# A change to a kernel

A Trainium2 kernel in Tile for eight cores. Each change is traced through the code before it is run; then its result is given, and at the end why.

## The inputs

From the reference program:

~~~python
D_MODEL = 2048
BATCH = 1
SEQ = 256
DEPTH = 2
N_META = 16
BLOCK = 128
META_PAD = BLOCK - N_META
SB_HEADS = 8
SB_HEAD_DIM = 128
SB_W = SB_HEADS * SB_HEAD_DIM
MLA_HEADS = 8
Q_LORA = 512
KV_LORA = 256
NOPE_DIM = 128
ROPE_DIM = 64
V_DIM = 128
MLA_W = MLA_HEADS * V_DIM
ROPE_THETA = 10000.0
D_FF = 5632
CONV_W = 3
EPS = 1e-6
IN_WIDTHS = (SB_W, SB_W, SB_W, Q_LORA, KV_LORA, ROPE_DIM, D_MODEL, D_MODEL)
D_IN = SB_W * 3 + Q_LORA + KV_LORA + ROPE_DIM + 2 * D_MODEL
kernel_name = "hybrid_stickbreak_mla_convglu"
_drawn_inputs = setup_float32
def setup_float32(seed: int = 0) -> dict:
    key = jax.random.key(0)
    ks = jax.random.split(key, 20)
    f32 = jnp.float32
    def nrm(k, shape, scale):
        return jax.random.normal(k, shape, f32) * scale
    def gain(k, shape):
        return 1.0 + 0.02 * jax.random.normal(k, shape, f32)
    return {
        "x": nrm(ks[0], (BATCH, SEQ, D_MODEL), 1.0),
        "meta_tokens": nrm(ks[1], (N_META, D_MODEL), 1.0),
        "norm_mix": gain(ks[2], (DEPTH, D_MODEL)),
        "w_in": nrm(ks[3], (DEPTH, D_MODEL, D_IN), D_MODEL ** -0.5),
        "q_norm": gain(ks[4], (DEPTH, Q_LORA)),
        "w_uq": nrm(ks[5], (DEPTH, Q_LORA, MLA_HEADS * (NOPE_DIM + ROPE_DIM)), Q_LORA ** -0.5),
        "kv_norm": gain(ks[6], (DEPTH, KV_LORA)),
        "w_ukv": nrm(ks[7], (DEPTH, KV_LORA, MLA_HEADS * (NOPE_DIM + V_DIM)), KV_LORA ** -0.5),
        "w_sb_out": nrm(ks[8], (DEPTH, SB_W, D_MODEL), SB_W ** -0.5),
        "w_mla_out": nrm(ks[9], (DEPTH, MLA_W, D_MODEL), MLA_W ** -0.5),
        "w_o": nrm(ks[10], (DEPTH, D_MODEL, D_MODEL), D_MODEL ** -0.5),
        "norm_ffn": gain(ks[11], (DEPTH, D_MODEL)),
        "w_up": nrm(ks[12], (DEPTH, D_MODEL, 2 * D_FF), D_MODEL ** -0.5),
        "conv_w": nrm(ks[13], (DEPTH, CONV_W, 2 * D_FF), CONV_W ** -0.5),
        "conv_b": nrm(ks[14], (DEPTH, 2 * D_FF), 0.02),
        "w_down": nrm(ks[15], (DEPTH, D_FF, D_MODEL), D_FF ** -0.5),
        "final_norm": gain(ks[16], (D_MODEL,)),
    }
def setup_float32(seed=0):
    import zlib
    import numpy as np
    out = dict(_drawn_inputs(seed))
    spreads = {}
    factors = {'norm_mix': 4.095,
     'q_norm': 8.0,
     'kv_norm': 8.0,
     'norm_ffn': 2.799,
     'conv_b': 2.814,
     'final_norm': 2.895}
    for name, (base, spread) in spreads.items():
        noise = np.random.default_rng([zlib.crc32(name.encode()), seed]).standard_normal(out[name].shape)
        drawn = base * np.exp(spread * noise) if base else spread * noise
        out[name] = __import__('jax').numpy.asarray(drawn.astype(out[name].dtype))
    for name, factor in factors.items():
        out[name] = (out[name] * factor).astype(out[name].dtype)
    return out
def setup_inputs():
    return {k: jnp.asarray(v).astype(jnp.bfloat16) for k, v in setup_float32(0).items()}
~~~

## The kernel

This version passes the check below.

~~~python
import numpy as np
import ml_dtypes
import concourse.bass as bass
from concourse import mybir
BF = mybir.dt.bfloat16
HF = mybir.dt.float16
F32 = mybir.dt.float32
ACT = mybir.ActivationFunctionType
ALU = mybir.AluOpType
AX = mybir.AxisListType
A8 = ("core_a", "core_b", "hbm")
G8 = [list(range(8))]
EPS = 1e-6
T = 272
META = 16
TT = [(0, 16), (16, 144), (144, 272)]
CHUNKS = [(0, 144), (144, 272)]
FF = 704
NEG = -1e30
def input_shard_spec():
    return {
        "norm_ffn": (None, A8),
        "final_norm": (A8,),
        "w_uq": (None, None, A8),
        "w_ukv": (None, None, A8),
        "w_sb_out": (None, None, A8),
        "w_mla_out": (None, None, A8),
        "w_o": (None, None, A8),
        "w_down": (None, None, A8),
    }
def _consts():
    bf = ml_dtypes.bfloat16
    k = np.arange(128)
    ident = np.eye(128)
    perm = np.zeros((128, 128))
    for m in range(64):
        perm[m, m] = 1
    for m in range(64, 96):
        perm[m - 32, m] = 1
    for m in range(96, 128):
        perm[m - 96, m] = 1
    dup = (k[:, None] % 64 == k[None, :] % 64).astype(float)
    ntri = -(k[:, None] >= k[None, :]).astype(float)
    negsb = np.where(k[:, None] < k[None, :], 0.0, NEG)
    negml = np.where(k[None, :] <= k[:, None], 0.0, NEG)
    cb = np.concatenate([ident, perm, dup, ntri, negsb, negml], axis=1).astype(bf)
    half = 32
    freqs = (10000.0 ** (-np.arange(half, dtype=np.float32) / half)).astype(np.float32)
    ang = np.arange(T, dtype=np.float32)[:, None] * freqs[None, :]
    c, s = np.cos(ang).T, np.sin(ang).T
    tb = np.concatenate([c, c, -s, s], axis=0).astype(np.float32)
    return cb, tb
def kernel(tc, ins, outs):
    nc = tc.nc
    V, S, PE, GP, SP = nc.vector, nc.scalar, nc.tensor, nc.gpsimd, nc.sync
    out = outs[0]
    pid = SP.partition_id()
    cb_np, tb_np = _consts()
    cb_d = nc.inline_tensor(cb_np, name="cbtab")
    tb_d = nc.inline_tensor(tb_np, name="tbtab")
    par = np.arange(16)[:, None] % 2
    sel_d = nc.inline_tensor(np.concatenate([np.repeat(par == 0, 128, 1), np.repeat(par == 1, 128, 1)], 1).astype(np.float32), name="seltab")
    S.preload_act_table_set("natural_log_exp_and_others")
    from contextlib import ExitStack
    with ExitStack() as es:
        cp = es.enter_context(tc.sbuf_pool(name="cst", bufs=1))
        wp = es.enter_context(tc.sbuf_pool(name="wts", bufs=1))
        ap1 = es.enter_context(tc.sbuf_pool(name="act1", bufs=1))
        wk = es.enter_context(tc.sbuf_pool(name="work", bufs=2))
        pm = es.enter_context(tc.psum_pool(name="pm", bufs=5))
        pz = es.enter_context(tc.psum_pool(name="pz", bufs=3))
        def psum(name, dt=F32, pool=None):
            return (pool or pm).tile([128, 512] if dt == F32 else [128, 1024], dt, name=name, tag="z" if pool is pz else "b")
        SYNC = mybir.DependencyInfo(mybir.DependencyClass.Sync, mybir.DependencyReason.DATA)
        DEPTH = 3
        hist = []
        hold = []
        def ld(out_, in_):
            d = SP.dma_start(out=out_, in_=in_)
            if hold:
                tc.add_manual_dep(d.ins, hold.pop().ins.name, SYNC, reason="load behind an exchange")
            if len(hist) >= DEPTH:
                tc.add_manual_dep(d.ins, hist[-DEPTH].ins.name, SYNC, reason="load depth")
            hist.append(d)
            if small:
                small.pop(0)()
            return d
        small = []
        def tmpf(name, n):
            return wk.tile([128, n], F32, name=name, tag="tf", bufs=7)
        def tmpb(name, n, p=128):
            return wk.tile([p, n], HF, name=name, tag="tbf", bufs=12)
        W = [dict(), dict()]
        cb = cp.tile([128, 768], BF, name="cb")
        S.dma_start(out=cb[:, 0:128], in_=cb_d[:, 0:128])
        gm = cp.tile([16, 128], BF, name="gm")
        SP.dma_start(out=gm[:], in_=ins["norm_mix"][0].rearrange("(a p) -> a p", p=128))
        gl = cp.tile([32, 128], BF, name="gl")
        V.memset(gl[:], 1.0)
        xtok = []
        def load_x(i):
            ts, te = TT[i]
            t_ = wp.tile([128, 8, 256], BF, name=f"xtok{i}", tag=f"wd{i}")
            v_ = t_[0:te - ts].rearrange("p a b -> p (a b)")
            SP.dma_start(out=v_, in_=ins["meta_tokens"][:, :] if i == 0 else ins["x"][0, ts - META:te - META, :])
            xtok.append(v_)
        load_x(0)
        load_x(1)
        def load_gl():
            for l in range(2):
                SP.dma_start(out=gl[16 + 2 * l:18 + 2 * l, :], in_=ins["norm_mix"][l, bass.ds(pid * 256, 256)].rearrange("(a p) -> a p", p=128))
                S.dma_start(out=gl[20 + 2 * l:22 + 2 * l, :], in_=ins["norm_ffn"][l].rearrange("(a p) -> a p", p=128))
                SP.dma_start(out=gl[26 + l:27 + l, 0:64], in_=ins["q_norm"][l:l + 1, bass.ds(pid * 64, 64)])
                SP.dma_start(out=gl[26 + l:27 + l, 64:96], in_=ins["kv_norm"][l:l + 1, bass.ds(pid * 32, 32)])
        S.dma_start(out=cb[:, 128:768], in_=cb_d[:, 128:768])
        S.dma_start(out=gl[24:26, :], in_=ins["final_norm"][:].rearrange("(a p) -> a p", p=128))
        ident, perm, dup, ntri, negsb, negml = [cb[:, 128 * i:128 * i + 128] for i in range(6)]
        cf = cp.tile([128, 256], F32, name="cf")
        V.tensor_copy(out=cf[:], in_=cb[:, 256:512])
        dupf, ntrif = cf[:, 0:128], cf[:, 128:256]
        idh = cp.tile([128, 128], HF, name="idh")
        V.tensor_copy(out=idh[:], in_=ident)
        tb = cp.tile([128, T], F32, name="tb")
        S.dma_start(out=tb[:], in_=tb_d[:, :])
        nonesf = cp.tile([128, 128], F32, name="nonesf")
        V.memset(nonesf[:], -1.0)
        sel2 = cp.tile([128, 2], BF, name="sel2")
        V.memset(sel2[:], 0.0)
        V.memset(sel2[0:64, 0:1], 1.0 / 512)
        V.memset(sel2[64:96, 1:2], 1.0 / 256)
        nones = cp.tile([128, 128], BF, name="nones")
        V.memset(nones[:], -1.0)
        o2048 = cp.tile([128, 128], BF, name="o2048")
        V.memset(o2048[:], 1.0 / 2048)
        onesf = cp.tile([128, 128], F32, name="onesf")
        V.memset(onesf[:], 1.0)
        epst = cp.tile([128, 1], F32, name="epst")
        V.memset(epst[:], EPS)
        sel16 = cp.tile([16, 2, 128], F32, name="sel16")
        S.dma_start(out=sel16[:].rearrange("p a b -> p (a b)"), in_=sel_d[:, :])
        pgm = psum("pgm", BF)
        PE.transpose(pgm[:, 0:16], gm[:], ident[0:16, 0:16])
        gmix = cp.tile([128, 16], F32, name="gmix")
        V.tensor_copy(out=gmix[:], in_=pgm[:, 0:16])
        gall = cp.tile([128, 32], F32, name="gall")
        def trans_gl():
            pgl = psum("pgl", BF)
            PE.transpose(pgl[:, 0:32], gl[:], ident[0:32, 0:32])
            V.tensor_copy(out=gall[:], in_=pgl[:, 0:32])
        def load_c(l):
            src = ins["w_in"][l].rearrange("(k p) c -> p k c", p=128)
            wc = wp.tile([128, 16, 104], BF, name=f"wc{l}", tag="wc")
            ld(wc[:, :, 0:64], src[:, :, bass.ds(pid * 64 + 3072, 64)])
            ld(wc[:, :, 64:96], src[:, :, bass.ds(pid * 32 + 3584, 32)])
            ld(wc[:, :, 96:104], src[:, :, bass.ds(pid * 8 + 3840, 8)])
            W[l]["c"] = wc
        def load_qkv(l):
            src = ins["w_in"][l].rearrange("(k p) c -> p k c", p=128)
            for i, n in enumerate("qkv"):
                w = wp.tile([128, 16, 128], BF, name=f"w{n}{l}", tag=f"w{n}")
                for hf in range(2):
                    ld(w[:, 8 * hf:8 * hf + 8], src[:, 8 * hf:8 * hf + 8, bass.ds(pid * 128 + 1024 * i, 128)])
                W[l][n] = w
        def load_gate(l):
            src = ins["w_in"][l].rearrange("(k p) c -> p k c", p=128)
            for i in range(2):
                w = wp.tile([128, 16, 256], BF, name=f"wg{i}{l}", tag=f"wg{i}")
                for hf in range(2):
                    ld(w[:, 8 * hf:8 * hf + 8], src[:, 8 * hf:8 * hf + 8, bass.ds(pid * 256 + 3904 + 2048 * i, 256)])
                W[l][f"g{i}"] = w
        def load_lora(l):
            uq = wp.tile([128, 4, 256], BF, name=f"uq{l}", tag="uq")
            ukv = wp.tile([128, 2, 256], BF, name=f"ukv{l}", tag="ukv")
            wu = ins["w_uq"][l].rearrange("(q a) c -> q a c", a=4)
            ld(uq[:, :, 0:192], wu)
            SP.dma_start(out=uq[:, :, 192:224], in_=wu[:, :, 160:192])
            SP.dma_start(out=uq[:, :, 224:256], in_=wu[:, :, 128:160])
            ld(ukv[:], ins["w_ukv"][l].rearrange("(q a) c -> q a c", a=2))
            W[l]["uq"], W[l]["ukv"] = uq, ukv
        def load_br(l):
            for n, key in (("sb", "w_sb_out"), ("ml", "w_mla_out")):
                w = wp.tile([128, 8, 256], BF, name=f"w{n}{l}", tag=f"w{n}")
                ld(w[:], ins[key][l].rearrange("(k p) c -> p k c", p=128))
                W[l][n] = w
        def load_wo(l):
            w = wp.tile([128, 16, 256], BF, name=f"wo{l}", tag="wo")
            src = ins["w_o"][l].rearrange("(k p) c -> p k c", p=128)
            for hf in range(2):
                ld(w[:, 8 * hf:8 * hf + 8], src[:, 8 * hf:8 * hf + 8])
            W[l]["o"] = w
        def up_off(jj):
            return 640 if jj == 10 else (jj % 2) * 768 + 128 * (jj // 2)
        def cwi(jj, t):
            i = 40 + t if jj == 10 else 20 * (jj % 2) + 5 * t + jj // 2
            return slice(i, i + 1)
        SEG = ((0, 704, 0), (704, 64, 5632 + 640), (768, 640, 5632))
        def load_cw(l):
            cw4 = wk.tile([44, 128], BF, name=f"cw4{l}", tag="cw4", bufs=2)
            def put(dst, src):
                small.append(lambda: SP.dma_start(out=dst, in_=src))
            for o, b in ((0, 0), (20, 5632)):
                put(cw4[o:o + 15, :], ins["conv_w"][l][:, bass.ds(pid * FF + b, 640)].rearrange("t (j f) -> t j f", f=128))
                put(cw4[o + 15:o + 20, :], ins["conv_b"][l, bass.ds(pid * FF + b, 640)].rearrange("(j f) -> j f", f=128))
            for o, b in ((0, 640), (64, 5632 + 640)):
                put(cw4[40:43, o:o + 64], ins["conv_w"][l][:, bass.ds(pid * FF + b, 64)])
                put(cw4[43:44, o:o + 64], ins["conv_b"][l:l + 1, bass.ds(pid * FF + b, 64)])
            W[l]["cw4"] = cw4
        def trans_cw(l):
            pc = psum(f"pcw{l}", BF)
            PE.transpose(pc[:, 0:44], W[l]["cw4"][:], ident[0:44, 0:44])
            cw = wk.tile([128, 44], F32, name=f"cw{l}", tag="cw", bufs=1)
            V.tensor_copy(out=cw[:, 0:20], in_=pc[:, 0:20])
            V.tensor_scalar(cw[:, 20:40], pc[:, 20:40], 0.5, None, ALU.mult)
            V.tensor_copy(out=cw[0:64, 40:44], in_=pc[0:64, 40:44])
            V.tensor_scalar(cw[64:128, 40:44], pc[64:128, 40:44], 0.5, None, ALU.mult)
            W[l]["cw"] = cw
        def load_up(l):
            ups = []
            src = ins["w_up"][l].rearrange("(k p) c -> p k c", p=128)
            for q in range(4):
                w = wp.tile([128, 4, 2 * FF], BF, name=f"wup{q}{l}", tag=f"wup{q}")
                for o, n_, b in SEG:
                    ld(w[:, :, o:o + n_], src[:, 4 * q:4 * q + 4, bass.ds(pid * FF + b, n_)])
                ups.append(w)
            W[l]["up"] = ups
        def load_down(l):
            dn = []
            src = ins["w_down"][l].rearrange("(r f) c -> f r c", r=8)
            for j in range(5):
                w = wp.tile([128, 8, 256], BF, name=f"wd{j}{l}", tag=f"wd{j}")
                ld(w[:], src[128 * j:128 * j + 128])
                dn.append(w)
            w = wp.tile([128, 4, 256], BF, name=f"wd5{l}", tag="wd5")
            ld(w[:], ins["w_down"][l].rearrange("(r f) c -> r f c", r=8)[:, 640:704].rearrange("r (p a) c -> r p a c", a=4))
            dn.append(w)
            W[l]["dn"] = dn
        h = ap1.tile([128, 2, T], F32, name="hres")
        xu = ap1.tile([128, 11, T + 2], HF, name="xu")
        V.memset(xu[:, :, 0:2], 0.0)
        NC = [ce - cs for cs, ce in CHUNKS]
        hgt = [ap1.tile([128, 16 * NC[c] + 16], HF, name=f"hg{c}", tag=f"hg{c}") for c in range(2)]
        sst = [ap1.tile([128, NC[c]], F32, name=f"ss{c}", tag=f"ss{c}") for c in range(2)]
        for s_ in sst:
            V.memset(s_[:], 0.0)
        def hgv(c, n):
            return hgt[c][:, 0:16 * n].rearrange("p (r a t) -> p r a t", r=8, a=2)
        ext = [ap1.tile([128, 32 * NC[c]], HF, name=f"ex{c}", tag=f"ex{c}") for c in range(2)]
        u4t = [ap1.tile([128, 12 * NC[c]], HF, name=f"u4{c}", tag=f"u4{c}") for c in range(2)]
        def exv(t, c, o, r, n):
            return t[c][:, o * n:(o + r) * n].rearrange("p (r t) -> p r t", r=r)
        def osb(c, n):
            return exv(ext, c, 0, 8, n)
        def oml(c, n):
            return exv(ext, c, 8, 8, n)
        def mrg(c, n):
            return ext[c][:, 16 * n:32 * n].rearrange("p (r a t) -> p r a t", r=8, a=2)
        def ub(c, j, n):
            return exv(ext, c, 8 * j, 8, n) if j < 4 else exv(u4t, c, 8 * (j - 4), 8 if j == 4 else 4, n)
        finbuf = [hgt[c][:, 0:8 * 258].rearrange("p (r f) -> p r f", r=8) for c in range(2)]
        cqb = [ap1.tile([128, 2, 4, NC[c]], HF, name=f"cq{c}") for c in range(2)]
        ckb = [ap1.tile([128, 2, 2, NC[c]], HF, name=f"ck{c}") for c in range(2)]
        krb = [ap1.tile([64, 2, NC[c]], HF, name=f"kr{c}") for c in range(2)]
        cst = [ap1.tile([16, NC[c]], F32, name=f"cst{c}") for c in range(2)]
        shared = [t[:] for t in hgt + sst + ext + u4t + cqb + ckb + krb + cst]
        def send_h(c, gi, cs, ce):
            n = ce - cs
            hg = wk.tile([128, 2, n], HF, name="hgs", tag="hgs")
            for a in range(2):
                V.tensor_scalar(hg[:, a, :], h[:, a, cs:ce], gall[:, 16 + 2 * gi + a:17 + 2 * gi + a], None, ALU.mult)
            bcast(hgv(c, n), hg[:], "R p a t -> S p R a t")
            sq = wk.tile([128, 2, n], BF, name="sqs", tag="sqs")
            S.activation(sq[:], h[:, :, cs:ce], ACT.Square)
            return sq
        def send_ss(c, sq):
            n = sq.shape[2]
            ps = psum("pssq")
            for a in range(2):
                PE.matmul(ps[:, 0:n], lhsT=o2048[:], rhs=sq[:, a, :], start=a == 0, stop=a == 1)
            row = wk.tile([1, n], F32, name="ssrow", tag="ssrow", bufs=1)
            S.copy(row[:], ps[0:1, 0:n])
            bcast(sst[c][0:8, 0:n], row[:], "R p t -> S (R p) t")
        def rstd_from(ps, n, tag):
            ln = tmpf("lnt", n)
            S.activation(ln[:], ps, ACT.Ln, bias=epst[:])
            rs = wk.tile([128, n], F32, name=f"rs{tag}", tag=f"rs{tag}", bufs=2)
            S.activation(rs[:], ln[:], ACT.Exp, scale=-0.5)
            return rs
        def get_rstd(c, n, tag):
            ps = psum("prs")
            PE.matmul(ps[:, 0:n], lhsT=onesf[:], rhs=sst[c][:, 0:n], start=True, stop=True)
            return rstd_from(ps[:, 0:n], n, tag)
        def logsig(x, n, np_):
            na = tmpb("lsa", n, 128)
            V.scalar_tensor_tensor(na[:np_], x, -1.0, x, ALU.mult, ALU.min)
            e = tmpf("lse", n)
            S.activation(e[:np_], na[:np_], ACT.Exp)
            ln = tmpf("lsl", n)
            S.activation(ln[:np_], e[:np_], ACT.Ln, bias=1.0)
            ls = tmpf("lss", n)
            V.scalar_tensor_tensor(ls[:np_], x, 0.0, ln[:np_], ALU.min, ALU.subtract)
            return ls
        load_c(0)
        load_x(2)
        load_gl()
        load_qkv(0)
        lo = wp.tile([128, 4, 2 * FF], HF, name="hlo", tag="wup3")
        lov = [lo[:].rearrange("p a b -> p (a b)")[:, 16 * cs:16 * ce].rearrange("p (k t) -> p k t", k=16) for cs, ce in CHUNKS]
        xsl = wp.tile([128, 8, 256], BF, name="xsl", tag="wd4")
        ld(xsl[0:16, 0, :], ins["meta_tokens"][:, bass.ds(pid * 256, 256)])
        ld(xsl[:, 1:3, :], ins["x"][0, :, bass.ds(pid * 256, 256)].rearrange("(b p) c -> p b c", p=128))
        load_lora(0)
        load_gate(0)
        load_br(0)
        load_cw(0)
        load_cw(1)
        load_wo(0)
        cc = es.enter_context(tc.collective(replica_groups=G8, shared_outs=shared, sems=88))
        nsem = [0]
        def bcast(dst, src, pat, sizes=None):
            s_ = cc.sems[nsem[0]]
            nsem[0] += 1
            inc = cc.remote_dma_broadcast_einops(dst, src, remote_sem=s_, repeat=pat, sizes=sizes)
            cc.wait_inc(s_, inc, acquire=[dst])
        es.enter_context(tc.manual_schedule(engines={mybir.EngineType.PE}))
        rs0 = [wk.tile([128, CHUNKS[c][1] - CHUNKS[c][0]], F32, name=f"rs0{c}", tag="rsP", bufs=2) for c in range(2)]
        sqj = wp.tile([128, 8, 256], BF, name="sqj", tag="wd3")
        def x_chunk(c):
            cs, ce = CHUNKS[c]
            n = ce - cs
            pms = psum("pms", pool=pz)
            tl = [i for i in range(3) if cs <= TT[i][0] and TT[i][1] <= ce]
            for i in tl:
                ts, te = TT[i]
                m = te - ts
                ms = wk.tile([128, 1], F32, name="ms0", tag="ms0", bufs=3)
                S.activation(sqj[0:m].rearrange("p a b -> p (a b)"), xtok[i], ACT.Square, scale=2048.0 ** -0.5, accum_out=ms[0:m])
                dg = wk.tile([128, 128], F32, name="dg0", tag="P", bufs=2)
                V.tensor_scalar(dg[0:m, 0:m], ident[0:m, 0:m], ms[0:m], None, ALU.mult)
                PE.matmul(pms[:, ts - cs:te - cs], lhsT=onesf[0:m, :], rhs=dg[0:m, 0:m], start=True, stop=True)
            lnt = tmpf("ln0", n)
            S.activation(lnt[:], pms[:, 0:n], ACT.Ln, bias=epst[:])
            S.activation(rs0[c][:], lnt[:], ACT.Exp, scale=-0.5)
            for k in range(16):
                pt = psum(f"px{k}", BF)
                for i in tl:
                    ts, te = TT[i]
                    PE.transpose(pt[:, ts - cs:te - cs], xtok[i][:, 128 * k:128 * k + 128], ident[0:te - ts, 0:te - ts])
                hk = hgv(c, n)[:, k // 2, k % 2, :]
                S.activation(hk, pt[:, 0:n], ACT.Copy, scale=gmix[:, k:k + 1])
                V.scalar_tensor_tensor(lov[c][:, k, :], pt[:, 0:n], gmix[:, k:k + 1], hk, ALU.mult, ALU.subtract)
        for l in range(2):
            w = W[l]
            qs = 0 if l == 0 else 14
            us = 0 if l == 0 else 16
            QC = [(qs, 144), (144, 272)]
            UC = [(us, 144), (144, 272)]
            XF = F32 if l == 0 else HF
            qT = ap1.tile([128, T], HF, name="qT", tag="qT")
            kT = ap1.tile([128, T], HF, name="kT", tag="kT")
            vT = ap1.tile([128, T], HF, name="vT", tag="vT")
            vtok = ap1.tile([128, 3, 128], HF, name="vtok", tag="vtok")
            gts = ap1.tile([128, 4, T], HF, name="gts", tag="gts")
            qn = ap1.tile([128, T], XF, name="qn", tag="qn")
            qr = ap1.tile([128, T], XF, name="qr", tag="qr")
            kn = ap1.tile([128, T], XF, name="kn", tag="kn")
            kr = ap1.tile([128, T], XF, name="kr", tag="kr")
            vm = ap1.tile([128, T], HF, name="vm", tag="vm")
            vmtok = ap1.tile([128, 3, 128], HF, name="vmtok", tag="vmtok")
            nv = 2 - l
            rsP = list(rs0)
            rsP = list(rs0)
            if l == 1:
                p_sqB = sqB
            def proj(c, lhs, name, s0):
                cs, ce = CHUNKS[c]
                v = hgv(c, ce - cs)
                ps = psum(name)
                for k in range(16):
                    PE.matmul(ps[:, 0:ce - s0], lhsT=lhs(k), rhs=v[:, k // 2, k % 2, s0 - cs:], start=k == 0, stop=k == 15)
                return ps[:, 0:ce - s0], rsP[c][:, s0 - cs:]
            def p_c(c):
                cs, ce = CHUNKS[c]
                n = ce - cs
                v = hgv(c, n)
                ps = psum("pc")[:104, 0:n]
                for k in range(16):
                    PE.matmul(ps, lhsT=w["c"][:, k, :], rhs=v[:, k // 2, k % 2, :], start=k == 0, stop=l == 1 and k == 15)
                if l == 0:
                    for k in range(16):
                        PE.matmul(ps, lhsT=w["c"][:, k, :], rhs=lov[c][:, k, :], start=False, stop=k == 15)
                else:
                    rsP[c] = get_rstd(c, n, "P")
                rs = rsP[c]
                cn = tmpf("cn", n)
                V.tensor_tensor(cn[:104], ps, rs[:104], ALU.mult)
                csd = wk.tile([104, 2, n], HF, name="csd", tag="csd")
                gc = gall[0:104, 26 + l:27 + l]
                V.tensor_scalar(csd[:, 0, :], cn[:104], gc, None, ALU.mult)
                if l == 0:
                    V.scalar_tensor_tensor(csd[:, 1, :], cn[:104], gc, csd[:, 0, :], ALU.mult, ALU.subtract)
                for v in range(nv):
                    bcast(cqb[c][:, v], csd[0:64, v, :], "R (p a) t -> S (R p) a t", dict(p=16))
                    bcast(ckb[c][:, v], csd[64:96, v, :], "R (p a) t -> S (R p) a t", dict(p=16))
                    bcast(krb[c][:, v], csd[96:104, v, :], "R p t -> S (R p) t")
                csq = wk.tile([104, n], BF, name="csq", tag="csq", bufs=1)
                S.activation(csq[:], cn[:104], ACT.Square)
                return csq
            def p_csend(c, csq):
                cs, ce = CHUNKS[c]
                n = ce - cs
                psq = psum("pcsq")
                PE.matmul(psq[0:2, 0:n], lhsT=sel2[0:104, :], rhs=csq[:], start=True, stop=True)
                crow = wk.tile([2, n], F32, name="crow", tag="crow", bufs=1)
                S.copy(crow[:], psq[0:2, 0:n])
                bcast(cst[c][:], crow[:], "R p t -> S (R p) t")
            def p_q(c):
                s0, ce = QC[c]
                ps, rs = proj(c, lambda k: w["q"][:, k, :], "pq", s0)
                V.scalar_tensor_tensor(qT[:, s0:ce], ps, 128.0 ** -0.5, rs, ALU.mult, ALU.mult)
            def p_kv(c, n_, dst):
                cs, ce = CHUNKS[c]
                ps, rs = proj(c, lambda k: w[n_][:, k, :], "p" + n_, cs)
                V.tensor_tensor(dst[:, cs:ce], ps, rs, ALU.mult)
            def gate(c, m):
                s0, ce = QC[c]
                n = ce - s0
                ps, rs = proj(c, lambda k: w[f"g{m // 2}"][:, k, 128 * (m % 2):128 * (m % 2) + 128], "pg", s0)
                gx = tmpb("gx", n, 128)
                V.tensor_tensor(gx[:], ps, rs, ALU.mult)
                ls = logsig(gx[:], n, 128)
                S.activation(gts[:, m, s0:ce], ls[:], ACT.Exp)
            def vtrans(c, src, dst):
                cs, ce = CHUNKS[c]
                for t, (ts, te) in enumerate(TT):
                    if ts >= cs and te <= ce:
                        pt = psum("pvt", HF)
                        PE.transpose(pt[0:te - ts, 0:128], src[:, ts:te], idh[:])
                        S.copy(dst[0:te - ts, t, :], pt[0:te - ts, 0:128])
            def sb_attn(c):
                cs, ce = QC[c]
                n = ce - cs
                nk = 2 if c == 0 else 3
                zs, sps, q0s = [], [], []
                for t in range(nk):
                    ks, ke = TT[t]
                    kl = ke - ks
                    q0 = max(cs, ks) - cs
                    z = psum(f"pz{t}", pool=pz)
                    diag = ke > cs
                    PE.matmul(z[:kl, q0:n], lhsT=kT[:, ks:ke], rhs=qT[:, cs + q0:ce], start=True, stop=not diag)
                    if diag:
                        o = max(cs - ks, 0)
                        PE.matmul(z[:kl, q0:ke - cs], lhsT=ident[:kl, :kl], rhs=negsb[:kl, o:kl], start=False, stop=True)
                    zz = z[:kl, q0:n]
                    az = tmpf("az", n)
                    S.activation(az[:kl, q0:n], zz, ACT.Abs)
                    ez = tmpf("ez", n)
                    S.activation(ez[:kl, q0:n], az[:kl, q0:n], ACT.Exp, scale=-1.0)
                    lz = tmpf("lz", n)
                    S.activation(lz[:kl, q0:n], ez[:kl, q0:n], ACT.Ln, bias=1.0)
                    sp = wk.tile([128, n], F32, name="spz", tag=f"spz{t}", bufs=1)
                    V.scalar_tensor_tensor(sp[:kl, q0:n], zz, 0.0, lz[:kl, q0:n], ALU.max, ALU.add)
                    zs.append(z)
                    sps.append(sp)
                    q0s.append(q0)
                yield
                vtrans(c, vT, vtok)
                wts = []
                for t in range(nk):
                    kl = TT[t][1] - TT[t][0]
                    z = zs[t]
                    for t2 in range(t, nk):
                        kl2 = TT[t2][1] - TT[t2][0]
                        lhs = ntrif[:kl2, :kl] if t2 == t else nonesf[:kl2, :kl]
                        PE.matmul(z[:kl, q0s[t2]:n], lhsT=lhs, rhs=sps[t2][:kl2, q0s[t2]:n], start=False, stop=t2 == nk - 1,
                                  skip_group_check=True)
                    wt = wk.tile([128, n], HF, name="wtz", tag=f"wtz{t}", bufs=1)
                    S.activation(wt[:kl, q0s[t]:n], z[:kl, q0s[t]:n], ACT.Exp)
                    wts.append(wt)
                yield
                po = psum("po")
                for t in range(nk):
                    kl = TT[t][1] - TT[t][0]
                    PE.matmul(po[:, q0s[t]:n], lhsT=vtok[:kl, t, :], rhs=wts[t][:kl, q0s[t]:n], start=t == 0, stop=t == nk - 1)
                os_ = tmpb("os_", n, 128)
                S.copy(os_[:], po[:, 0:n])
                bcast(osb(c, n), os_[:], "R p t -> S p R t")
            def mla_attn(c):
                cs, ce = CHUNKS[c]
                n = ce - cs
                p1 = psum("pcs1")
                for i in range(2):
                    PE.matmul(p1[:, i * n:i * n + n], lhsT=sel16[:, i, :], rhs=cst[c][:], start=True, stop=True)
                lnc = wk.tile([128, 2 * n], F32, name="lnc", tag="lnc", bufs=1)
                S.activation(lnc[:], p1[:, 0:2 * n], ACT.Ln, bias=epst[:])
                rqk = wk.tile([128, 2 * n], F32, name="rqk", tag="rqk", bufs=1)
                S.activation(rqk[:], lnc[:], ACT.Exp, scale=-0.5)
                rq, rk = rqk[:, 0:n], rqk[:, n:2 * n]
                tbq = tmpf("tbq", n)
                V.tensor_tensor(tbq[:], tb[:, cs:ce], rq, ALU.mult)
                sc = 192.0 ** -0.5
                ps = psum("pkr")
                for v in range(nv):
                    PE.matmul(ps[:, 0:n], lhsT=perm[0:64, :], rhs=krb[c][:, v, :], start=v == 0, stop=v == nv - 1)
                kt = tmpf("krt", n) if l == 0 else tmpb("krt", n)
                V.tensor_tensor(kt[:], ps[:, 0:n], tb[:, cs:ce], ALU.mult)
                def lora(name, wt, o, src, m):
                    ps = psum(name)
                    for a in range(m * nv):
                        PE.matmul(ps[:, 0:n], lhsT=wt[:, a % m, o:o + 128], rhs=src[c][:, a // m, a % m, :], start=a == 0, stop=a == m * nv - 1)
                    return ps[:, 0:n]
                V.tensor_tensor(kn[:, cs:ce], lora("pkn", w["ukv"], 0, ckb, 2), rk, ALU.mult)
                V.tensor_tensor(vm[:, cs:ce], lora("pvm", w["ukv"], 128, ckb, 2), rk, ALU.mult)
                V.scalar_tensor_tensor(qn[:, cs:ce], lora("pqn", w["uq"], 0, cqb, 4), sc, rq, ALU.mult, ALU.mult)
                V.scalar_tensor_tensor(qr[:, cs:ce], lora("pqr", w["uq"], 128, cqb, 4), sc, tbq[:], ALU.mult, ALU.mult)
                ps = psum("pkr2")
                PE.matmul(ps[:, 0:n], lhsT=dupf if l == 0 else dup, rhs=kt[:], start=True, stop=True)
                S.copy(kr[:, cs:ce], ps[:, 0:n])
                yield
                vtrans(c, vm, vmtok)
                cs = QC[c][0]
                n = ce - cs
                PT = wk.tile([128, 3, n], HF, name="PT", tag="PT", bufs=1)
                qtl = []
                for t, (ts, te) in enumerate(TT):
                    if not (te > cs and te <= ce):
                        continue
                    q0 = max(ts, cs)
                    ql = te - q0
                    ps = psum("pS")
                    PE.matmul(ps[:ql, 0:te], lhsT=qn[:, q0:te], rhs=kn[:, 0:te], start=True, stop=False)
                    PE.matmul(ps[:ql, 0:te], lhsT=qr[:, q0:te], rhs=kr[:, 0:te], start=False, stop=False)
                    PE.matmul(ps[:ql, ts:te], lhsT=ident[:te - ts, q0 - ts:te - ts], rhs=negml[:te - ts, :te - ts], start=False, stop=True)
                    nm = wk.tile([128, 1], F32, name="nm", tag="nm")
                    V.tensor_reduce(nm[:ql], ps[:ql, 0:te], AX.X, ALU.max, negate=True)
                    P = wk.tile([128, T], HF, name="P", tag="P")
                    sm = wk.tile([128, 1], F32, name="sm", tag="sm")
                    S.activation(P[:ql, 0:te], ps[:ql, 0:te], ACT.Exp, bias=nm[:ql], accum_out=sm[:ql])
                    ri = wk.tile([128, 1], F32, name="ri", tag="ri")
                    V.reciprocal(ri[:ql], sm[:ql])
                    P2 = wk.tile([128, T], HF, name="P2", tag="P2")
                    V.tensor_scalar(P2[:ql, 0:te], P[:ql, 0:te], ri[:ql], None, ALU.mult)
                    qtl.append((t, q0, te, P2))
                yield
                for t, q0, te, P2 in qtl:
                    ql = te - q0
                    for t2 in range(t + 1):
                        s2, e2 = TT[t2]
                        pt = psum("pPT", HF)
                        PE.transpose(pt[0:e2 - s2, 0:ql], P2[:ql, s2:e2], idh[:ql, :ql])
                        V.tensor_copy(out=PT[0:e2 - s2, t2, q0 - cs:te - cs], in_=pt[0:e2 - s2, 0:ql])
                yield
                po = psum("pom")
                for t in range(2 if c == 0 else 3):
                    kl = TT[t][1] - TT[t][0]
                    q0 = max(cs, TT[t][0]) - cs
                    PE.matmul(po[:, q0:n], lhsT=vmtok[:kl, t, :], rhs=PT[:kl, t, q0:n], start=t == 0, stop=t == (1 if c == 0 else 2))
                om = tmpb("om", n, 128)
                S.copy(om[:], po[:, 0:n])
                bcast(oml(c, n), om[:], "R p t -> S p R t")
            def branch(c):
                cs, ce = QC[c]
                n = ce - cs
                ms = wk.tile([128, 2, n], HF, name="ms", tag="ms")
                for a in range(2):
                    ts_ = []
                    for i, (wn, ob) in enumerate((("sb", osb), ("ml", oml))):
                        ps = psum("pbr")
                        for k in range(8):
                            PE.matmul(ps[:, 0:n], lhsT=w[wn][:, k, 128 * a:128 * a + 128], rhs=ob(c, n)[:, k, :], start=k == 0, stop=k == 7)
                        t_ = tmpf("mt", n)
                        V.tensor_tensor(t_[:], ps[:, 0:n], gts[:, 2 * i + a, cs:ce], ALU.mult)
                        ts_.append(t_)
                    V.tensor_tensor(ms[:, a, :], ts_[0][:], ts_[1][:], ALU.add)
                bcast(mrg(c, n), ms[:], "R p a t -> S p R a t")
            def out_proj(c):
                cs, ce = QC[c]
                n = ce - cs
                for a in range(2):
                    ps = psum("pwo")
                    for k in range(16):
                        PE.matmul(ps[:, 0:n], lhsT=w["o"][:, k, 128 * a:128 * a + 128], rhs=mrg(c, n)[:, k // 2, k % 2, :], start=k == 0, stop=k == 15)
                    V.tensor_tensor(h[:, a, cs:ce], ps[:, 0:n], h[:, a, cs:ce], ALU.add)
                return send_h(c, 2 + l, cs, ce)
            rsF = [None, None]
            ya, yt, th, late, prev = {}, {}, {}, [], []
            def up_tile(c, jj):
                cs, ce = QC[c]
                n = ce - cs
                cw = w["cw"]
                ps = psum("pup")
                for k in range(16):
                    PE.matmul(ps[:, 0:n], lhsT=w["up"][k // 4][:, k % 4, up_off(jj):up_off(jj) + 128], rhs=hgv(c, n)[:, k // 2, k % 2, :],
                              start=k == 0, stop=k == 15)
                if rsF[c] is None:
                    rsF[c] = get_rstd(c, n, "F")
                V.tensor_tensor(xu[:, jj, 2 + cs:2 + ce], ps[:, 0:n], rsF[c][:], ALU.mult)
                cs, ce = UC[c]
                n = ce - cs
                y0 = tmpf("y0", n)
                S.activation(y0[:], xu[:, jj, 2 + cs:2 + ce], ACT.Identity, bias=cw[:, cwi(jj, 3)], scale=cw[:, cwi(jj, 2)])
                conv_rest()
                prev.append((c, jj, y0))
            def conv_rest():
                if not prev:
                    return
                c, jj, y0 = prev.pop()
                cs, ce = UC[c]
                n = ce - cs
                cw = w["cw"]
                y1 = tmpf("y1", n)
                V.scalar_tensor_tensor(y1[:], xu[:, jj, 1 + cs:1 + ce], cw[:, cwi(jj, 1)], y0[:], ALU.mult, ALU.add)
                y = tmpb("y", n, 128)
                V.scalar_tensor_tensor(y[:], xu[:, jj, cs:ce], cw[:, cwi(jj, 0)], y1[:], ALU.mult, ALU.add)
                yt[c, jj] = y
                for f in ([lambda: act_a(c, jj)] if jj % 2 == 0 else []) + ([lambda: glu(c, jj // 2)] if jj % 2 or jj == 10 else []):
                    if late is not None and rsF[1] is None:
                        late.append(f)
                    else:
                        f()
            def act_a(c, jj):
                n = UC[c][1] - UC[c][0]
                t_ = tmpb("th", n, 128)
                S.activation(t_[:], yt[c, jj][:], ACT.Tanh, scale=0.5)
                th[c, jj] = t_
            def glu(c, j):
                n = UC[c][1] - UC[c][0]
                m = 128 if j < 5 else 64
                a = yt[c, 2 * j]
                if j < 5:
                    g = yt[c, 2 * j + 1][:]
                else:
                    g = tmpb("ygc", n, 64)[:]
                    S.copy(g, a[64:128, :])
                yy = tmpb("yy", n, 128)
                V.tensor_tensor(yy[:m], a[:m], g, ALU.mult)
                u = tmpb("u", n, 128)
                V.scalar_tensor_tensor(u[:m], th[c, 2 * j][:m], 1.0, yy[:m], ALU.add, ALU.mult)
                bcast(ub(c, j, n), u[:m], "R p t -> S p R t" if j < 5 else "R (p a) t -> S (R p) a t", None if j < 5 else dict(p=16))
            def rstd_late():
                rsF[1] = get_rstd(1, QC[1][1] - QC[1][0], "F")
                for f in late:
                    f()
                late.clear()
            def down(c, mid=None):
                cs, ce = UC[c]
                n = ce - cs
                pss = [psum(f"pd{a}") for a in range(2)]
                for j in range(6):
                    nk = 8 if j < 5 else 4
                    for a in range(2):
                        for k in range(nk):
                            PE.matmul(pss[a][:, 0:n], lhsT=w["dn"][j][:, k, 128 * a:128 * a + 128], rhs=ub(c, j, n)[:, k, :],
                                      start=j == 0 and k == 0, stop=j == 5 and k == nk - 1)
                    if j == 1 and mid is not None:
                        mid()
                for a in range(2):
                    V.tensor_tensor(h[:, a, cs:ce], pss[a][:, 0:n], h[:, a, cs:ce], ALU.add)
            def send_final(c):
                ts, te = TT[1 + c]
                fin = wk.tile([128, 258], HF, name="fins", tag="fins", bufs=1)
                hg = wk.tile([128, 2, 128], HF, name="hgf", tag="hgs")
                sq = wk.tile([128, 2, 128], BF, name="sqf", tag="sqs")
                S.activation(sq[:], h[:, :, ts:te], ACT.Square)
                pt = psum("pft", HF)
                pq = psum("pfq")
                for a in range(2):
                    V.tensor_scalar(hg[:, a, :], h[:, a, ts:te], gall[:, 24 + a:25 + a], None, ALU.mult)
                    PE.transpose(pt[:, 128 * a:128 * a + 128], hg[:, a, :], idh[:])
                    PE.matmul(pq[:, 0:1], lhsT=sq[:, a, :], rhs=o2048[:, 0:1], start=a == 0, stop=a == 1)
                V.tensor_copy(out=fin[:, 0:256], in_=pt[:, 0:256])
                V.tensor_copy(out=fin[:, 256:257].bitcast(BF), in_=pq[:, 0:1])
                V.tensor_tensor(fin[:, 257:258].bitcast(BF), pq[:, 0:1], fin[:, 256:257].bitcast(BF), ALU.subtract)
                bcast(finbuf[c], fin[:], "R p f -> S p R f")
            if l == 0:
                x_chunk(0)
                trans_gl()
            cq0 = p_c(0)
            if l == 0:
                x_chunk(1)
            else:
                send_ss(1, p_sqB)
            p_q(0)
            p_csend(0, cq0)
            p_kv(0, "k", kT)
            sbA, sbB, mlA, mlB = sb_attn(0), sb_attn(1), mla_attn(0), mla_attn(1)
            cq1 = p_c(1)
            p_kv(0, "v", vT)
            p_csend(1, cq1)
            next(sbA)
            if l == 0:
                for a in range(2):
                    pt = psum(f"ph{a}", BF)
                    for i, (ts, te) in enumerate(TT):
                        PE.transpose(pt[:, ts:te], xsl[0:te - ts, i, 128 * a:128 * a + 128], ident[0:te - ts, 0:te - ts])
                    V.tensor_copy(out=h[:, a, :], in_=pt[:, 0:T])
                load_up(0)
                load_down(0)
            p_q(1)
            p_kv(1, "k", kT)
            next(sbA)
            p_kv(1, "v", vT)
            if l == 0:
                load_c(1)
                load_qkv(1)
            next(mlA)
            next(sbA, None)
            next(sbB)
            gate(0, 0)
            next(mlA)
            gate(0, 1)
            next(sbB)
            next(mlA)
            gate(0, 2)
            next(mlA, None)
            next(mlB)
            next(sbB, None)
            if l == 0:
                load_lora(1)
            gate(0, 3)
            next(mlB)
            gate(1, 0)
            gate(1, 1)
            next(mlB)
            branch(0)
            next(mlB, None)
            gate(1, 2)
            gate(1, 3)
            if l == 0:
                load_gate(1)
            trans_cw(l)
            with tc.manual_schedule(engines={mybir.EngineType.DVE, mybir.EngineType.Activation}):
                sqA = out_proj(0)
                branch(1)
                send_ss(0, sqA)
                if l == 0:
                    load_br(1)
                up_tile(0, 0)
                up_tile(0, 1)
                sqB = out_proj(1)
                if l == 0:
                    load_wo(1)
                up_tile(0, 2)
                send_ss(1, sqB)
                for jj in range(3, 6):
                    up_tile(0, jj)
                rstd_late()
                for jj in range(6, 11):
                    up_tile(0, jj)
                for jj in range(11):
                    up_tile(1, jj)
                conv_rest()
                if l == 0:
                    hold.append(cc.last_trigger)
                    load_up(1)
                    down(0)
                    S.preload_act_table_set("natural_log_exp_and_others")
                    sqA = send_h(0, 1, *CHUNKS[0])
                    down(1, lambda: send_ss(0, sqA))
                    load_down(1)
                    sqB = send_h(1, 1, *CHUNKS[1])
                else:
                    down(0)
                    S.preload_act_table_set("natural_log_exp_and_others")
                    down(1, lambda: send_final(0))
                    send_final(1)
        for c in range(2):
            fb = finbuf[c]
            ssv = hgt[c][:, 0:8 * 258].bitcast(BF).rearrange("p (r f) -> p r f", r=8)[:, :, 256:258]
            ms_ = wk.tile([128, 1], F32, name="fms", tag="fms")
            V.tensor_reduce(ms_[:], ssv, AX.XY, ALU.add)
            ln = wk.tile([128, 1], F32, name="fln", tag="fln")
            S.activation(ln[:], ms_[:], ACT.Ln, bias=epst[:])
            rs = wk.tile([128, 1], F32, name="frs", tag="frs")
            S.activation(rs[:], ln[:], ACT.Exp, scale=-0.5)
            ot = ext[c][:, 0:2048].bitcast(BF).rearrange("p (r f) -> p r f", r=8)
            V.tensor_scalar(ot, fb[:, :, 0:256], rs[:], None, ALU.mult)
            SP.dma_start(out=out[0, 128 * c:128 * c + 128, :].rearrange("p (r f) -> p r f", r=8), in_=ot)
~~~

## The check

Each version is built for the chip and then run in the instruction-level simulator with its race detector on. The run must end, and the outputs must be finite and agree with the reference within bounds. A version can fail by a data race, a semaphore race, a deadlock, NaN or inf, wrong values, a read of memory that it has not written, or a refusal by the build. The simulator fills memory that was never written with NaN and refuses most reads of bytes that still belong to an earlier tile. Tile gives a tile its slot at its first write; tiles of one tag take their slots in the order in which the code first writes them, while other ready work may be reordered; a deadlock over slots is found when the kernel is built.

## Change 1, to the kernel above

~~~diff
--- before.py
+++ after.py
@@ -165,8 +165,8 @@
             src = ins["w_in"][l].rearrange("(k p) c -> p k c", p=128)
             for i in range(2):
                 w = wp.tile([128, 16, 256], BF, name=f"wg{i}{l}", tag=f"wg{i}")
-                for hf in range(2):
-                    ld(w[:, 8 * hf:8 * hf + 8], src[:, 8 * hf:8 * hf + 8, bass.ds(pid * 256 + 3904 + 2048 * i, 256)])
+                for hf in range(4):
+                    ld(w[:, 4 * hf:4 * hf + 4], src[:, 4 * hf:4 * hf + 4, bass.ds(pid * 256 + 3904 + 2048 * i, 256)])
                 W[l][f"g{i}"] = w
         def load_lora(l):
             uq = wp.tile([128, 4, 256], BF, name=f"uq{l}", tag="uq")
@@ -180,13 +180,15 @@
         def load_br(l):
             for n, key in (("sb", "w_sb_out"), ("ml", "w_mla_out")):
                 w = wp.tile([128, 8, 256], BF, name=f"w{n}{l}", tag=f"w{n}")
-                ld(w[:], ins[key][l].rearrange("(k p) c -> p k c", p=128))
+                src = ins[key][l].rearrange("(k p) c -> p k c", p=128)
+                for hf in range(2):
+                    ld(w[:, 4 * hf:4 * hf + 4], src[:, 4 * hf:4 * hf + 4])
                 W[l][n] = w
         def load_wo(l):
             w = wp.tile([128, 16, 256], BF, name=f"wo{l}", tag="wo")
             src = ins["w_o"][l].rearrange("(k p) c -> p k c", p=128)
-            for hf in range(2):
-                ld(w[:, 8 * hf:8 * hf + 8], src[:, 8 * hf:8 * hf + 8])
+            for hf in range(4):
+                ld(w[:, 4 * hf:4 * hf + 4], src[:, 4 * hf:4 * hf + 4])
             W[l]["o"] = w
         def up_off(jj):
             return 640 if jj == 10 else (jj % 2) * 768 + 128 * (jj // 2)
@@ -220,7 +222,9 @@
             for q in range(4):
                 w = wp.tile([128, 4, 2 * FF], BF, name=f"wup{q}{l}", tag=f"wup{q}")
                 for o, n_, b in SEG:
-                    ld(w[:, :, o:o + n_], src[:, 4 * q:4 * q + 4, bass.ds(pid * FF + b, n_)])
+                    for i in range(1 if n_ == 64 else 2):
+                        ks = slice(0, 4) if n_ == 64 else slice(2 * i, 2 * i + 2)
+                        ld(w[:, ks, o:o + n_], src[:, 4 * q:4 * q + 4][:, ks, bass.ds(pid * FF + b, n_)])
                 ups.append(w)
             W[l]["up"] = ups
         def load_down(l):
@@ -228,7 +232,8 @@
             src = ins["w_down"][l].rearrange("(r f) c -> f r c", r=8)
             for j in range(5):
                 w = wp.tile([128, 8, 256], BF, name=f"wd{j}{l}", tag=f"wd{j}")
-                ld(w[:], src[128 * j:128 * j + 128])
+                for i in range(2):
+                    ld(w[:, 4 * i:4 * i + 4], src[128 * j:128 * j + 128, 4 * i:4 * i + 4])
                 dn.append(w)
             w = wp.tile([128, 4, 256], BF, name=f"wd5{l}", tag="wd5")
             ld(w[:], ins["w_down"][l].rearrange("(r f) c -> r f c", r=8)[:, 640:704].rearrange("r (p a) c -> r p a c", a=4))
@@ -324,30 +329,43 @@
         es.enter_context(tc.manual_schedule(engines={mybir.EngineType.PE}))
         rs0 = [wk.tile([128, CHUNKS[c][1] - CHUNKS[c][0]], F32, name=f"rs0{c}", tag="rsP", bufs=2) for c in range(2)]
         sqj = wp.tile([128, 8, 256], BF, name="sqj", tag="wd3")
-        def x_chunk(c):
+        def x_chunk(c, pcs):
             cs, ce = CHUNKS[c]
             n = ce - cs
-            pms = psum("pms", pool=pz)
             tl = [i for i in range(3) if cs <= TT[i][0] and TT[i][1] <= ce]
-            for i in tl:
-                ts, te = TT[i]
-                m = te - ts
-                ms = wk.tile([128, 1], F32, name="ms0", tag="ms0", bufs=3)
-                S.activation(sqj[0:m].rearrange("p a b -> p (a b)"), xtok[i], ACT.Square, scale=2048.0 ** -0.5, accum_out=ms[0:m])
-                dg = wk.tile([128, 128], F32, name="dg0", tag="P", bufs=2)
-                V.tensor_scalar(dg[0:m, 0:m], ident[0:m, 0:m], ms[0:m], None, ALU.mult)
-                PE.matmul(pms[:, ts - cs:te - cs], lhsT=onesf[0:m, :], rhs=dg[0:m, 0:m], start=True, stop=True)
-            lnt = tmpf("ln0", n)
-            S.activation(lnt[:], pms[:, 0:n], ACT.Ln, bias=epst[:])
-            S.activation(rs0[c][:], lnt[:], ACT.Exp, scale=-0.5)
+            mss = {}
+            def square(i):
+                m = TT[i][1] - TT[i][0]
+                mss[i] = wk.tile([128, 1], F32, name="ms0", tag="ms0", bufs=3)
+                S.activation(sqj[0:m].rearrange("p a b -> p (a b)"), xtok[i], ACT.Square, scale=2048.0 ** -0.5, accum_out=mss[i][0:m])
+            def latents(k):
+                PE.matmul(pcs, lhsT=W[0]["c"][:, k, :], rhs=hgv(c, n)[:, k // 2, k % 2, :], start=k == 0, stop=False)
+                PE.matmul(pcs, lhsT=W[0]["c"][:, k, :], rhs=lov[c][:, k, :], start=False, stop=k == 15)
+            if c == 0:
+                square(0)
             for k in range(16):
-                pt = psum(f"px{k}", BF)
+                pt = psum(f"px{k}", BF, pool=pz)
                 for i in tl:
                     ts, te = TT[i]
                     PE.transpose(pt[:, ts - cs:te - cs], xtok[i][:, 128 * k:128 * k + 128], ident[0:te - ts, 0:te - ts])
                 hk = hgv(c, n)[:, k // 2, k % 2, :]
                 S.activation(hk, pt[:, 0:n], ACT.Copy, scale=gmix[:, k:k + 1])
                 V.scalar_tensor_tensor(lov[c][:, k, :], pt[:, 0:n], gmix[:, k:k + 1], hk, ALU.mult, ALU.subtract)
+                if k >= 2:
+                    latents(k - 2)
+            square(tl[-1])
+            latents(14)
+            latents(15)
+            pms = psum("pms", pool=pz)
+            for i in tl:
+                ts, te = TT[i]
+                m = te - ts
+                dg = wk.tile([128, 128], F32, name="dg0", tag="P", bufs=2)
+                V.tensor_scalar(dg[0:m, 0:m], ident[0:m, 0:m], mss[i][0:m], None, ALU.mult)
+                PE.matmul(pms[:, ts - cs:te - cs], lhsT=onesf[0:m, :], rhs=dg[0:m, 0:m], start=True, stop=True)
+            lnt = tmpf("ln0", n)
+            S.activation(lnt[:], pms[:, 0:n], ACT.Ln, bias=epst[:])
+            S.activation(rs0[c][:], lnt[:], ACT.Exp, scale=-0.5)
         for l in range(2):
             w = W[l]
             qs = 0 if l == 0 else 14
@@ -383,12 +401,13 @@
                 n = ce - cs
                 v = hgv(c, n)
                 ps = psum("pc")[:104, 0:n]
-                for k in range(16):
-                    PE.matmul(ps, lhsT=w["c"][:, k, :], rhs=v[:, k // 2, k % 2, :], start=k == 0, stop=l == 1 and k == 15)
                 if l == 0:
+                    x_chunk(c, ps)
+                    if c == 0:
+                        trans_gl()
+                else:
                     for k in range(16):
-                        PE.matmul(ps, lhsT=w["c"][:, k, :], rhs=lov[c][:, k, :], start=False, stop=k == 15)
-                else:
+                        PE.matmul(ps, lhsT=w["c"][:, k, :], rhs=v[:, k // 2, k % 2, :], start=k == 0, stop=k == 15)
                     rsP[c] = get_rstd(c, n, "P")
                 rs = rsP[c]
                 cn = tmpf("cn", n)
@@ -673,18 +692,18 @@
                 V.tensor_tensor(fin[:, 257:258].bitcast(BF), pq[:, 0:1], fin[:, 256:257].bitcast(BF), ALU.subtract)
                 bcast(finbuf[c], fin[:], "R p f -> S p R f")
             if l == 0:
-                x_chunk(0)
-                trans_gl()
-            cq0 = p_c(0)
-            if l == 0:
-                x_chunk(1)
+                with tc.manual_schedule(engines={mybir.EngineType.DVE, mybir.EngineType.Activation}):
+                    cq0 = p_c(0)
+                    cq1 = p_c(1)
             else:
+                cq0 = p_c(0)
                 send_ss(1, p_sqB)
             p_q(0)
             p_csend(0, cq0)
             p_kv(0, "k", kT)
             sbA, sbB, mlA, mlB = sb_attn(0), sb_attn(1), mla_attn(0), mla_attn(1)
-            cq1 = p_c(1)
+            if l == 1:
+                cq1 = p_c(1)
             p_kv(0, "v", vT)
             p_csend(1, cq1)
             next(sbA)
@@ -700,9 +719,6 @@
             p_kv(1, "k", kT)
             next(sbA)
             p_kv(1, "v", vT)
-            if l == 0:
-                load_c(1)
-                load_qkv(1)
             next(mlA)
             next(sbA, None)
             next(sbB)
@@ -715,8 +731,6 @@
             next(mlA, None)
             next(mlB)
             next(sbB, None)
-            if l == 0:
-                load_lora(1)
             gate(0, 3)
             next(mlB)
             gate(1, 0)
@@ -726,19 +740,21 @@
             next(mlB, None)
             gate(1, 2)
             gate(1, 3)
-            if l == 0:
-                load_gate(1)
             trans_cw(l)
             with tc.manual_schedule(engines={mybir.EngineType.DVE, mybir.EngineType.Activation}):
                 sqA = out_proj(0)
                 branch(1)
                 send_ss(0, sqA)
-                if l == 0:
-                    load_br(1)
                 up_tile(0, 0)
                 up_tile(0, 1)
                 sqB = out_proj(1)
                 if l == 0:
+                    hold.append(cc.last_trigger)
+                    load_c(1)
+                    load_qkv(1)
+                    load_lora(1)
+                    load_gate(1)
+                    load_br(1)
                     load_wo(1)
                 up_tile(0, 2)
                 send_ss(1, sqB)
~~~

### Trace

1. The hunks, in order.
 - `load_gate`, `load_br`, `load_wo`, `load_up`, `load_down`: one DMA becomes several; tags `wg*`, `wsb`, `wml`, `wo`, `wup*`, `wd*`; the `hist` and `small` lists.
 - `x_chunk(c, pcs)`: squares moved, `px` tiles move to pool `pz` (3 banks), the latent matmuls are interleaved, `pms` goes to the end.
 - `p_c`: layer 0 calls `x_chunk` and `trans_gl`; layer 1 keeps its plain loop.
 - Layer head: `p_c(0)` and `p_c(1)` both run before `p_q(0)`, with DVE and Activation in manual order. Tags `csq` (1), `csd` (2), `tf` (7), `P` (2).
 - Layer-1 loads `c`, `qkv`, `lora`, `gate`, `br` move after `out_proj(1)`, behind `hold.append(cc.last_trigger)`.

2. Do the split loads cover the same bytes? Gate and wo: `hf` 0..3 gives rows 0:4, 4:8, 8:12, 12:16 of 16. Branch: 0:4, 4:8 of 8. Down: 0:4, 4:8 of 8 in both `w` and `src`, for j 0..4; `wd5` is unchanged. Up: for the 704 and 640 segments `ks` is 0:2, then 2:4; for 64 it is 0:4. `src[:, 4 * q:4 * q + 4][:, ks, ...]` selects the same rows relative to 4q as `w[:, ks, ...]`. Columns 0:704, 704:768, 768:1408 sum to 1408 = 2·FF. Covered.

3. Does the `small` list still empty in time? Each `load_cw` adds 2·2 + 2·2 = 8 closures, so 16. `load_wo(0)` now pops 4 and `load_up(0)` makes 4·(2+1+2) = 20 calls, popping the other 12. Earlier it took 2 + 12 + 2 of the down loads. All `cw4` rows (0:40, and 40:44 over 64 + 64 columns) are issued before `trans_cw(0)` in code. The `if small:` guard covers the later calls.

4. `x_chunk(0)` by hand. n = 144, `tl` = [0, 1]. `square(0)` runs; k=0 and k=1 transpose into z slots 0 and 1. At k=2 px2 takes slot 2, then `latents(0)` reads hgv row 0 and lov row 0, both written at k=0. At k=3 px3 needs px0 released: its readers are `hk` on Activation and the lov instruction on DVE, neither of which needs px3. Middle, k=8: px8 waits for px5, then `latents(6)`. Last: k=15 gives `latents(13)`, then `square(1)`, `latents(14)`, `latents(15)`. No PE instruction waits for one behind it, and the two manual orders (hk k, lov k) run the same way. This closes.

5. Is the `pc` accumulation group right? `start=k == 0` is only on hgv at k=0; `stop=k == 15` only on the lov matmul at k=15; 32 matmuls as before, alternated. Transposes fall between them. The Trainium skill's PSUM page says a flagged first matmul, or a 2-byte transpose, clears the bits of its whole bank on the 32-partition quadrants that its output touches. Here px tiles are in pool `pz` and `pc` in `pm`, so different banks; the group's bits survive. A `[128, 1024]` BF tile is 2048 bytes, the same as the F32 `z` tile. px column counts 16 and 128 are even and start on 4-byte boundaries, so the transpose pairs are aligned words.

6. `pms`: allocated after px15, it needs px13's bank. Its two matmuls (16 and 128 columns) both use `start=True`, each clearing bits in one bank. Neither accumulates and the columns are disjoint, so the data remains. `mss[0]` and `mss[1]` exist: `square(0)`, then `square(tl[-1])` = `square(1)`. For c=1, `tl` = [2] and `square(tl[-1])` gives `mss[2]`; the `if c == 0` guard skips the other. Three `ms0` tiles in three slots.

7. Who writes `rs0[c]` and `gall` before `cn`? `rs0[c]` is written at the end of `x_chunk(c, ps)`; `rsP = list(rs0)` holds the same tiles. `trans_gl()` follows `x_chunk(0)`, and its DVE copy of `gall` is ahead of `gc = gall[0:104, 26 + l:27 + l]` in the manual order. The source `gl` was memset and loaded by `load_gl()` earlier. No read precedes its write.

8. `dg` on tag `P` has 2 slots: two tiles in c=0; the c=1 tile waits for the first `pms` matmul, already ahead on PE. `tf` holds ln0 and cn per chunk, four of seven. `csd` has two slots for two live tiles. `sqj` in `wd3` is written by successive squares on Activation and read by nothing; `load_down(0)` comes later.

9. The tight one: `csq` has `bufs=1`, and now `cq1` is written before `p_csend(0, cq0)` in code. Is that a slot cycle? The second `S.activation(csq[:], cn[:104], ACT.Square)` waits for the first tile's only reader, `PE.matmul(psq[0:2, 0:n], lhsT=sel2[0:104, :], rhs=csq[:], ...)`. On PE, what stands before that matmul: both chunks' px transposes, latents and `pms`, the pgl transpose of `trans_gl()`, then the 16 matmuls of `p_q(0)`, which read `w["q"]` and hgv of chunk 0. The `pm` banks used in order are pgm, pc0, pgl, pc1, pq, then pcsq. pcsq reuses pgm's bank, freed by the `gmix` copy. None of these needs the second Square.

10. The other side of the same wait: the second Square is the last Activation instruction of its manual block, so nothing of `x_chunk(1)` stands behind it. `rs0[1]` and all `hk` come earlier; DVE's cn and csd for chunk 1 come from them. `S.copy(crow[:], psq[0:2, 0:n])` may sit behind the Square on Activation, but the release of `csq` does not need that copy. So PE reaches pcsq(0), the slot frees, the Square runs, then the crow copy, and later pcsq(1). It is a stall, with no cycle.

11. Exchange order: csd(1) is now sent ahead of crow(0). csd(1) depends on nothing received, and crow(0) on nothing received in layer 0, so no core waits for another's later message. The number of `bcast` calls is unchanged and each takes its own semaphore from `nsem`, so the 88 still serve. Remote overwrite of `hgt` still follows merged-branch data, which needs each core's gates; those lines did not move.

12. Moved layer-1 loads. Their tags are single-slot; all layer-0 readers of `wc`, `wq`, `wk`, `wv`, `uq`, `ukv`, `wg*`, `wsb`, `wml` are earlier in code, and `wo`'s are in `out_proj(1)`, just before. `hold.append(cc.last_trigger)` takes the trigger of `send_h(1, 2, ...)`; `hold.pop()` in the first `ld` ties load_c(1) to it. That trigger needs only layer-0 weights, whose loads precede this one. The `hist[-3]` entries of `load_c(1)` are layer-0 down loads (`wd4`, `wd5`); of the earlier tiles only xsl held one of these slots, and its readers are earlier. Layer 1 finds every name in `W[1]`: c, q, k, v, uq, ukv, g0, g1, sb, ml, o, then up and dn; cw4 and cw come from `load_cw(1)` and `trans_cw(1)`. The later hold before `load_up(1)` finds the list empty again.

13. Operand legality: hk reads PSUM on Activation and writes HF to SBUF; the lov instruction has one PSUM tensor and one SBUF tensor. These are the earlier forms in a different bank pool. No new SBUF tile is added.

14. Weighing. No certain fault was met. The riskiest new access is the second `csq` write into a one-slot tag whose earlier reader comes later in code; `p_csend(0, cq0)`'s matmul stands on PE with no dependence on that write, which closes it. What remains is how the manual order of two more engines is treated at build time for that slot. The forecast is a pass.

Verdict before the run: it passes the check (chance of passing: 83 in 100).

### Result

The version passed the check.

## Why change 1 passed

A near version read memory that it had not written, or went out of bounds:

~~~text
concourse.bass_interp.WorkerFailure: Worker process crashed during simulation: 1 (exit code 1), 2 (exit code 1), 3 (exit code 1), 4 (exit code 1), 5 (exit code 1), 6 (exit code 1), 7 (exit code 1), 8 (exit code 1)
Worker 1 raised RuntimeError: Attempt to read data for sbuf tensor gall_153 (id: 22) accessed memory that's uninitialized
(The other workers' errors are in this exception's `raised`, and on stderr.)
~~~

From that version to this one:

~~~diff
--- before.py
+++ after.py
@@ -404,4 +404,6 @@
                 if l == 0:
                     x_chunk(c, ps)
+                    if c == 0:
+                        trans_gl()
                 else:
                     for k in range(16):
@@ -694,5 +696,4 @@
                     cq0 = p_c(0)
                     cq1 = p_c(1)
-                trans_gl()
             else:
                 cq0 = p_c(0)
~~~

The riskiest place is the first read of `gall` inside `p_c(0)`: `gc = gall[0:104, 26 + l:27 + l]`, used by `V.tensor_scalar(csd[:, 0, :], cn[:104], gc, None, ALU.mult)`. The only writer is `V.tensor_copy(out=gall[:], in_=pgl[:, 0:32])` in `trans_gl`. The starting kernel called `trans_gl()` between `x_chunk(0)` and `p_c(0)`. Change 1 moves `x_chunk` inside `p_c`, and here the call moves there too: `if c == 0:` / `trans_gl()` stands after `x_chunk(c, ps)` and before `cn` and `csd`. The copy is therefore traced before the read, and Tile derives the read-after-write wait from that.

The near version had `trans_gl()` after both `p_c` calls. The `csd` instructions then came before any write of `gall`; a dependency tracker finds no earlier writer, so the read went ahead, and the message names it: `sbuf tensor gall_153` "accessed memory that's uninitialized". The message does not name the reading instruction; the `gc` operand of chunk 0 is the likely one.

The deciding rule, from the code and the message: a write traced after a read cannot supply it.

The one-slot `csq` tag also holds: the matmul in `p_csend(0, cq0)` does not need the second Square.

On a chip. No chip run of this version is shown, and a pass in the simulator leaves that open.

The trace in hindsight. The forecast was right. Step 7 decided it: it asked who writes `gall` before `gc` and found `trans_gl()` after `x_chunk(c, ps)`, the line the near version lacked there. Step 9 closed the other real risk, the one-slot `csq`.

Step 3's count holds: before the change `load_wo(0)` popped 2 closures, `load_up(0)` with 4·3 = 12 calls popped 12, and the down loads popped the last 2, which makes 16.

Step 1 is loose in two places. `load_gate` and `load_wo` had two DMAs per weight, not one, and now have four. Both `p_c` calls precede `p_q(0)` in layer 0 only; in layer 1 `p_c(1)` still comes after it.

Step 9 lists banks "pgm, pc0, pgl, pc1, pq, then pcsq", which recounts to five before pcsq, so it holds.

Step 12's reasoning on the moved loads, and the doubt left in step 14 over manual order and that slot, are settled for the simulator by the pass.

To carry over. When a change folds one helper into another, list each tile the receiving helper reads and check that its writer's call is still traced before that read, here `trans_gl()` before `gc`.
